# A change to a kernel

A Trainium2 kernel in Tile. Each change is traced through the code before it is run; then its result is given, and at the end why.

## The inputs

From the reference program:

~~~python
D_MODEL = 1024
BATCH = 1
SEQ = 256
DEPTH = 2
MEM_LEN = 256
D_RG = 1024
RG_BLOCKS = 4
RG_BLOCK = D_RG // RG_BLOCKS
RG_C = 8.0
CONV_W = 4
D_ML = 1024
ML_HEADS = 4
ML_HEAD_DIM = D_ML // ML_HEADS
ML_CHUNK = 128
D_XA = 1024
XA_HEADS = 4
XA_HEAD_DIM = D_XA // XA_HEADS
N_BRANCH = 3
N_IN = 2 * D_RG + 2 * D_ML + 2 * ML_HEADS + D_XA + N_BRANCH * D_MODEL
D_FF = 3584
N_EXPERTS = 8
TOP_K = 2
MOE_BLOCK = 128
N_DENSE = (DEPTH + 1) // 2
N_MOE = DEPTH // 2
EPS = 1e-6
kernel_name = "hybrid_rglru_mlstm_memxattn_moe"
~~~

The reference program's inputs, by name, type and shape:

~~~text
x: float32 [1, 256, 1024]
mem: float32 [1, 256, 1024]
norm_mix_g: float32 [2, 1024]
w_in: float32 [2, 1024, 8200]
conv_rg_w: float32 [2, 4, 1024]
conv_rg_b: float32 [2, 1024]
rg_w_a: float32 [2, 4, 256, 256]
rg_b_a: float32 [2, 1024]
rg_w_x: float32 [2, 4, 256, 256]
rg_b_x: float32 [2, 1024]
rg_lambda: float32 [2, 1024]
conv_ml_w: float32 [2, 4, 1024]
conv_ml_b: float32 [2, 1024]
ml_w_q: float32 [2, 4, 256, 256]
ml_w_k: float32 [2, 4, 256, 256]
ml_w_v: float32 [2, 4, 256, 256]
ml_b_i: float32 [2, 4]
ml_b_f: float32 [2, 4]
ml_norm_g: float32 [2, 1024]
mem_norm_g: float32 [2, 1024]
w_kv: float32 [2, 1024, 2048]
w_br_rg: float32 [2, 1024, 1024]
w_br_ml: float32 [2, 1024, 1024]
w_br_xa: float32 [2, 1024, 1024]
b_merge: float32 [2, 3072]
w_out: float32 [2, 1024, 1024]
norm_ffn_g: float32 [2, 1024]
ffn_w1: float32 [1, 1024, 3584]
ffn_w3: float32 [1, 1024, 3584]
ffn_w2: float32 [1, 3584, 1024]
router_w: float32 [1, 1024, 8]
router_b: float32 [1, 8]
moe_w1: float32 [1, 8, 1024, 3584]
moe_w3: float32 [1, 8, 1024, 3584]
moe_w2: float32 [1, 8, 3584, 1024]
final_norm_g: float32 [1024]
~~~

## The kernel

This version passes the check below. Parts that the changes do not touch are left out, as marked.

~~~python
from contextlib import ExitStack
import concourse.bass as bass
import concourse.tile as tile
from concourse import mybir
from concourse._compat import with_exitstack
F32 = mybir.dt.float32
F32R = mybir.dt.float32r
I32 = mybir.dt.int32
U32 = mybir.dt.uint32
AF = mybir.ActivationFunctionType
OP = mybir.AluOpType
AX = mybir.AxisListType
P = 128
T = 256
D = 1024
KB = D // P
L = 2
H = 4
HD = 256
FF = 3584
NF = FF // 512
NE = 8
EPS = 1e-6
BIG = 1.0e4
RAWS = 6
PARTS = 5
PAD = 128
WS_AT = (16, 48)
WM_AT = (0, 0)
EVERY = 3
AHEAD = ((1, 0, 0), (3, 0, 0), (1, 0, 1), (3, 0, 1), (2, 0, 0))
PER = 160
(V_NORM, V_RGW, V_RGB, V_BA, V_BX, V_LAM, V_MLW, V_MLB, V_MLG, V_MEMG, V_BM, V_FFN) = (
    0, 8, 40, 48, 56, 64, 72, 104, 112, 120, 128, 152)
V_FIN = L * PER
V_BI = V_FIN + 8
V_RB = V_BI + 8 * L
NV = V_RB + NE
C_ID, C_TS, C_TI, C_MB, C_IO = 0, 128, 256, 384, 512
NC_ = C_IO + T
S_Q, S_U, S_AX, S_AY, S_G, S_K, S_BR, S_OUT = 0, 2, 4, 6, 8, 14, 16, 22
@with_exitstack
def trunk(ctx, tc, xT, memT, vecs, consts, lin, linm, gif, bdw, rtw, f1, f3, f2, e1, e3, e2, out):
    nc = tc.nc
    cp = ctx.enter_context(tc.tile_pool(name="cp", bufs=1))
    up = ctx.enter_context(tc.tile_pool(name="up", bufs=10))
    wp = ctx.enter_context(tc.tile_pool(name="wp", bufs=2))
    gp = ctx.enter_context(tc.tile_pool(name="gp", bufs=2))
    sp = ctx.enter_context(tc.tile_pool(name="sp", bufs=2))
    pp = ctx.enter_context(tc.tile_pool(name="pp", bufs=4, space=bass.MemoryType.PSUM))
    seq = [0]
    st = None
    def nm(s):
        seq[0] += 1
        return f"{s}{seq[0]}"
    def view(t, shape, at):
        size = 1
        for n in shape[1:]:
            size *= n
        t = t[:, at:at + size]
        n = [0, 0] + list(shape[2:])
        if len(shape) == 3:
            return t.rearrange("p (a b) -> p a b", b=n[2])
        if len(shape) == 4:
            return t.rearrange("p (a c b) -> p a c b", c=n[2], b=n[3])
        return t
    def unit(dt=F32, shape=(P, KB, T), name="u"):
        return up.tile(list(shape), dt, tag="u", name=nm(name))
    def bank(tag="mm"):
        return pp.tile([P, 512], F32, tag=tag, name=nm(tag))
    def small(shape, tag, dt=F32, bufs=2):
        return sp.tile(list(shape), dt, tag=tag, name=nm(tag), bufs=bufs)
    def scr(shape, dt=F32):
        return small(shape, "t2", dt, bufs=3)
    act = nc.scalar.activation
    dve = nc.vector
    stt = nc.vector.scalar_tensor_tensor
    vec = cp.tile([P, NV], F32, name="vec")
    con = cp.tile([P, NC_], F32, name="con")
    x = cp.tile([P, KB, T], F32, name="x")
    ident = con[:, C_ID:C_ID + P]
    ones = cp.tile([P, P], F32, name="ones")
    def lcol(l, off, b):
        return vec[:, l * PER + off + b:l * PER + off + b + 1]
    def mm(o, lhsT, rhs, start, stop, **kw):
        nc.tensor.matmul(o, lhsT, rhs, start=start, stop=stop, **kw)
    def transpose(o, i):
        n = i.shape[0]
        nc.tensor.transpose(o, i, con[0:n, C_ID:C_ID + n])
    def passes(o, wh, wl, xh, xl, first, last, **kw):
        mm(o, wh, xh, first, False, **kw)
        mm(o, wh, xl, False, False, **kw)
        mm(o, wl, xh, False, last, **kw)
    def split(hi, lo, src):
        act(hi, src, AF.Copy)
        dve.tensor_sub(lo, src, hi.bitcast(F32))
    def wload(src):
        halves = []
        for hf in range(2):
            raw = wp.tile(list(src.shape)[1:], F32, tag="raw", name=nm("raw"), bufs=RAWS)
            nc.sync.dma_start(raw, src[hf])
            halves.append(raw)
        return halves
    def half(shape, tag, at):
        return view(wp.tile([P, 1024 + PAD], F32R, tag=tag, name=nm(tag), bufs=PARTS), shape, at)
    def wsplit(src, at):
        shape = list(src.shape)
        hi, lo = half(shape, "whi", at[0]), half(shape, "wlo", at[1])
        split(hi, lo, src)
        return hi, lo
    def gated(shape):
        return [gp.tile(list(shape), F32R, tag=tag, name=nm(tag), bufs=2) for tag in ("gh_", "gl_")]
    def ws_half(raw, xh, xl, ps):
        for h in range(2):
            wh, wl = wsplit(raw[:, h * 4:(h + 1) * 4], WS_AT)
            for j in range(2):
                for k in range(4):
                    kk = h * 4 + k
                    passes(ps[:, j * T:(j + 1) * T], wh[:, k, j * P:(j + 1) * P], wl[:, k, j * P:(j + 1) * P],
                           xh[:, kk], xl[:, kk], kk == 0 and j == 0, kk == KB - 1, skip_group_check=True)
    def ws_slab(src, xh, xl, done):
        raw = wload(src)
        for hf in range(2):
            ps = bank()
            ws_half(raw[hf], xh, xl, ps)
            done(hf * 2, ps)
    def wm_slab(src, xh, xl, done):
        raw = wload(src)
        pss = [bank(), bank()]
        for q in range(4):
            wh, wl = wsplit(raw[q // 2][:, (q % 2) * 2:(q % 2 + 1) * 2], WM_AT)
            for t in range(2):
                for k in range(2):
                    kk = q * 2 + k
                    passes(pss[t], xh[:, kk, t * P:(t + 1) * P], xl[:, kk, t * P:(t + 1) * P], wh[:, k], wl[:, k],
                           kk == 0, kk == KB - 1)
        for t in range(2):
            done(t, pss[t])
    def recip_sqrt(o, src, scale, shape):
        s = scr(shape)
        act(s, src, AF.Sqrt, bias=eps, scale=scale)
        dve.reciprocal(o, s)
    def rstd_of(src):
        sq = unit(name="sq")
        ps = bank("ax")
        for b in range(0, KB, 2):
            act(sq[:, b:b + 2], src[:, b:b + 2], AF.Square)
            dve.tensor_add(sq[:, b], sq[:, b], sq[:, b + 1])
            mm(ps[:, :T], ones, sq[:, b], b == 0, b == KB - 2)
        r = small((P, T), "rstd", bufs=1)
        recip_sqrt(r, ps[:, :T], 1.0 / D, (P, T))
        return r
    def norm_split(src, gcol):
        r = rstd_of(src)
        hi = unit(F32R, name="nh")
        lo = unit(F32R, name="nl")
        for b in range(KB):
            t = small((P, T), "nt", bufs=2)
            stt(t, src[:, b], gcol(b), r, op0=OP.mult, op1=OP.mult)
            split(hi[:, b], lo[:, b], t)
        return hi, lo
    def log1p(o, t, shape, tag):
# ... lines 163 to 170 left out
        for c in (15.0, 13.0, 11.0, 9.0, 7.0, 5.0, 3.0):
            stt(a, a, 1.0 / c, s2, op0=OP.add, op1=OP.mult)
        stt(o, a, 1.0, s, op0=OP.add, op1=OP.mult)
        dve.tensor_scalar_mul(o, o, 2.0)
    def mem_load(l):
        m = unit(name="mem")
        for b in range(0, KB, 4):
            nc.sync.dma_start(m[:, b:b + 4], memT[:, b:b + 4])
        return m
    def mem_split(l, m):
# ... lines 181 to 183 left out
        ps = bank("ax")
        for b in range(0, KB, 2):
            act(sq[:, b:b + 2], m[:, b:b + 2], AF.Square)
            for k in (b, b + 1):
                dve.tensor_scalar_mul(m[:, k], m[:, k], lcol(l, V_MEMG, k))
            split(mh[:, b:b + 2], ml[:, b:b + 2], m[:, b:b + 2])
            dve.tensor_add(sq[:, b], sq[:, b], sq[:, b + 1])
            mm(ps[:, :T], ones, sq[:, b], b == 0, b == KB - 2)
        r = small((P, T), "mrstd", bufs=1)
        recip_sqrt(r, ps[:, :T], 1.0 / D, (P, T))
        kT = unit(name="kT")
        v = unit(shape=(P, 2, D), name="v")
        rt = small((P, 2), "mrt", bufs=1)
        return mh, ml, r, rt, sq, kT, v
    def kv_slab(l, st, i):
        mh, ml, r, rt, sq, kT, v = st
        if i < 2:
            def done(b, ps):
                for j in range(2):
                    dve.tensor_mul(kT[:, i * 4 + b + j], ps[:, j * T:(j + 1) * T], r)
            ws_slab(lin[l, S_K + i], mh, ml, done)
            if i == 1:
                ps = bank("ax")
                for t in range(2):
                    for b in range(0, KB, 2):
                        mm(ps[:, t:t + 1], sq[:, b, t * P:(t + 1) * P], ones[:, 0:1], b == 0, b == KB - 2)
                recip_sqrt(rt, ps[:, 0:2], 1.0 / D, (P, 2))
        else:
            s = slice((i - 2) * 512, (i - 1) * 512)
            wm_slab(linm[l, i], mh, ml, lambda t, ps: act(v[:, t, s], ps, AF.Copy, scale=rt[:, t:t + 1]))
    def to_unit(dst, base):
        return lambda b, ps: act(dst[:, base + b:base + b + 2], ps.rearrange("p (b t) -> p b t", b=2), AF.Copy)
    def attention(l, kT, v, q, yh, yl):
        for h in range(H):
            ps = bank("ax")
# ... lines 219 to 221 left out
            ps3 = ps.rearrange("p (t m) -> p t m", t=2)
            mx = small((P, 2), "amx")
            dve.tensor_reduce(mx, ps3, op=OP.max, axis=AX.X)
            nb = small((P, 2), "anb")
            dve.tensor_scalar_mul(nb, mx, -1.0 / 16.0)
            p = scr((P, 2, T))
            sm = small((P, 2), "asm")
            for t in range(2):
                act(p[:, t], ps3[:, t], AF.Exp, bias=nb[:, t:t + 1], scale=1.0 / 16.0, accum_out=sm[:, t:t + 1])
            rs = small((P, 2), "ars")
            dve.reciprocal(rs, sm)
            for t in range(2):
                dve.tensor_scalar_mul(p[:, t], p[:, t], rs[:, t:t + 1])
            pt = bank("ax")
            for m in range(2):
                for t in range(2):
# ... lines 238 to 245 left out
    def conv(dst, src, l, wo, bo):
        for b in range(KB):
            act(dst[:, b], src[:, b], AF.Identity, bias=lcol(l, bo, b), scale=lcol(l, wo + 24, b))
            for k in (2, 1, 0):
                s = 3 - k
                stt(dst[:, b, s:], src[:, b, :T - s], lcol(l, wo + 8 * k, b), dst[:, b, s:], op0=OP.mult, op1=OP.add)
    def bd_load(i, l):
        raw = wp.tile([P, 4, 2, 256], F32, tag="raw", name=nm("raw"), bufs=RAWS)
        nc.sync.dma_start(raw, bdw[l, i])
        return raw
    def pair(src):
        hi, lo = gated((P, 2, T))
        split(hi, lo, src)
        return hi, lo
    def bd_cm(w, g, s):
        ps = bank("ax")
        for j in range(2):
            c = slice(j * P, (j + 1) * P)
            for ib in range(2):
                passes(ps[:, j * T:(j + 1) * T], w[0][:, g, ib, c], w[1][:, g, ib, c], s[0][:, ib], s[1][:, ib],
                       ib == 0, ib == 1)
        return ps
    def bd_tm(ps, w, g, s, t, j):
        tk = slice(t * P, (t + 1) * P)
        for ib in range(2):
            passes(ps[:, j * 256:(j + 1) * 256], s[0][:, ib, tk], s[1][:, ib, tk], w[0][:, g, ib], w[1][:, g, ib],
                   ib == 0, ib == 1)
    def rg_a(l):
        lam = vec[:, l * PER + V_LAM:l * PER + V_LAM + 8]
        n = small((P, 8), "lmn")
        t = small((P, 8), "lmt")
        o = small((P, 8), "lmo")
        stt(n, lam, -1.0, lam, op0=OP.mult, op1=OP.max)
        act(t, n, AF.Exp, scale=-1.0)
        log1p(o, t, (P, 8), "lp")
        dve.tensor_scalar(n, lam, -1.0, 0.0, op0=OP.mult, op1=OP.max)
        dve.tensor_add(o, o, n)
        dve.tensor_scalar_mul(o, o, 8.0)
        return o
    def rglru(l, ax):
# ... lines 286 to 303 left out
        act(a, r, AF.Exp, scale=-1.0)
# ... lines 305 to 313 left out
        return xc
    def rg_out(l, xc, ay, yh, yl):
        for s in (slice(0, 4), slice(4, 8)):
            dve.tensor_mul(xc[:, s], xc[:, s], ay[:, s])
            split(yh[:, s], yl[:, s], xc[:, s])
    def mlstm(l, u, zps, o, yh, yl):
# ... lines 320 to 330 left out
        act(t, n, AF.Exp, scale=-1.0)
        log1p(ls, t, (P, 2, H), "lz")
        stt(ls, zf, 0.0, ls, op0=OP.min, op1=OP.subtract)
# ... lines 334 to 345 left out
        M = small((4, 256), "zM", bufs=1)
# ... lines 347 to 354 left out
        pt = bank("ax")
# ... lines 356 to 361 left out
        act(em, em, AF.Exp, scale=-1.0)
# ... lines 363 to 409 left out
        WT = []
        pden = bank("ax")
        for c in range(2):
# ... lines 413 to 416 left out
            E = scr((P, H, P))
# ... lines 418 to 469 left out
        for b in range(0, KB, 2):
# ... lines 471 to 474 left out
            for j in range(2):
                g = lcol(l, V_MLG, b + j)
                act(yh[:, b + j], ps[:, j * T:(j + 1) * T], AF.Copy, scale=g)
                stt(yl[:, b + j], ps[:, j * T:(j + 1) * T], g, yh[:, b + j].bitcast(F32), op0=OP.mult, op1=OP.subtract)
    def merge(l, br, hh, hl, yh, yl, mg, first):
        for s in range(2):
            rg = wload(lin[l, S_G + 2 * br + s])
            rb = wload(lin[l, S_BR + 2 * br + s])
            for hf in range(2):
                b = s * 4 + hf * 2
                pg = bank()
                ws_half(rg[hf], hh, hl, pg)
                sg = scr((P, 2, T))
                for j in range(2):
                    act(sg[:, j], pg[:, j * T:(j + 1) * T], AF.Sigmoid, bias=lcol(l, V_BM + 8 * br, b + j))
                pb = bank()
                ws_half(rb[hf], yh, yl, pb)
                pb3 = pb.rearrange("p (b t) -> p b t", b=2)
                if first:
                    dve.tensor_mul(mg[:, b:b + 2], sg, pb3)
                else:
                    dve.tensor_mul(sg, sg, pb3)
                    dve.tensor_add(mg[:, b:b + 2], mg[:, b:b + 2], sg)
    def mixer(l, kv, hh, hl, before, after):
        u = unit(name="mu")
        for s in range(2):
            ws_slab(lin[l, S_U + s], hh, hl, to_unit(u, 4 * s))
        gw = small((P, KB, 8), "gw", bufs=1)
        nc.scalar.dma_start(gw, gif[l])
        gh = half((P, KB, P), "whi", WS_AT[0])
        gl = half((P, KB, P), "wlo", WS_AT[1])
        nc.gpsimd.memset(gh.bitcast(F32), 0.0)
        nc.gpsimd.memset(gl.bitcast(F32), 0.0)
        split(gh[:, :, 0:8], gl[:, :, 0:8], gw)
        zps = bank("ax")
        for k in range(KB):
            passes(zps[:, :T], gh[:, k], gl[:, k], hh[:, k], hl[:, k], k == 0, k == KB - 1)
        zT = small((8, T), "zrw", bufs=1)
        dve.tensor_copy(zT, zps[0:8, :T])
# ... lines 514 to 517 left out
        for s in range(2):
            ws_slab(lin[l, S_Q + s], hh, hl, to_unit(q, 4 * s))
        xh = unit(F32R, name="xah")
        xl = unit(F32R, name="xal")
        attention(l, kv[0], kv[1], q, xh, xl)
        o = unit(shape=(P, 2, D), name="o")
        for s in range(2):
            wm_slab(linm[l, s], hh, hl, lambda t, ps: act(o[:, t, s * 512:(s + 1) * 512], ps, AF.Sigmoid))
        mh = unit(F32R, name="mlh")
        ml = unit(F32R, name="mll")
        mlstm(l, u, zps, o, mh, ml)
        ax = unit(name="ax")
        for s in range(2):
            ws_slab(lin[l, S_AX + s], hh, hl, to_unit(ax, 4 * s))
        xc = rglru(l, ax)
        ay = unit(name="ay")
        for s in range(2):
            ws_slab(lin[l, S_AY + s], hh, hl, lambda b, ps: act(
                ay[:, s * 4 + b:s * 4 + b + 2], ps.rearrange("p (b t) -> p b t", b=2), AF.Gelu_apprx_tanh))
        mg = unit(name="mg")
        merge(l, 2, hh, hl, xh, xl, mg, True)
        rh = unit(F32R, name="rgh")
        rl = unit(F32R, name="rgl")
        rg_out(l, xc, ay, rh, rl)
        merge(l, 1, hh, hl, mh, ml, mg, False)
        merge(l, 0, hh, hl, rh, rl, mg, False)
        if l == 0:
            nonlocal st
# ... lines 546 to 548 left out
        for b in range(0, KB, 2):
            split(gh_[:, b:b + 2], gl_[:, b:b + 2], mg[:, b:b + 2])
        before(mg)
        raws = [wload(lin[l, S_OUT + s]) for s in range(2)]
        for b in range(0, KB, 2):
            ps = bank()
# ... lines 555 to 557 left out
    def ffn(l, hh, hl):
        ys = [bank("ax") for _ in range(4)]
        def second(c, gs):
            raw = wload(f2[c])
            for j in range(4):
                wh, wl = wsplit(raw[j // 2][:, j % 2], WS_AT)
                gh, gl = gs[j // 2]
                for d in range(KB):
                    o = ys[d // 2][:, (d % 2) * T:(d % 2 + 1) * T]
                    passes(o, wh[:, d * P:(d + 1) * P], wl[:, d * P:(d + 1) * P], gh[:, j % 2], gl[:, j % 2],
                           c == 0 and j == 0 and d % 2 == 0, c == NF - 1 and j == 3, skip_group_check=True)
        pend = None
        for c in range(NF):
            r1 = wload(f1[c])
            r3 = wload(f3[c])
            gs = []
            for hf in range(2):
                p1 = bank()
                ws_half(r1[hf], hh, hl, p1)
                s1 = scr((P, 512))
                act(s1, p1, AF.Silu)
                p3 = bank()
                ws_half(r3[hf], hh, hl, p3)
                dve.tensor_mul(s1, s1, p3)
                gh, gl = gated((P, 2, T))
                split(gh, gl, s1.rearrange("p (b t) -> p b t", b=2))
                gs.append((gh, gl))
            if pend is not None:
                second(*pend)
            pend = (c, gs)
        second(*pend)
        for d in range(0, KB, 2):
            dve.tensor_add(x[:, d:d + 2], x[:, d:d + 2], ys[d // 2].rearrange("p (b t) -> p b t", b=2))
    def moe_in(l):
        rw = small((P, KB, NE), "gw", bufs=1)
        nc.scalar.dma_start(rw, rtw)
        for b in range(KB):
            dve.tensor_scalar_mul(rw[:, b], rw[:, b], lcol(l, V_FFN, b))
# ... lines 596 to 598 left out
        def after(b0):
            for b in (b0, b0 + 1):
                for t in range(2):
                    tk = slice(t * P, (t + 1) * P)
                    transpose(xt[t][b // 4][:, (b % 4) * P:(b % 4 + 1) * P], x[:, b, tk])
                    mm(pl[:, t * NE:(t + 1) * NE], x[:, b, tk], rw[:, b], b == 0 and t == 0, b == KB - 1,
                       skip_group_check=True)
            if b0 % 4 == 2:
                for t in range(2):
                    jk = scr((P, 512))
                    act(jk, xt[t][b0 // 4], AF.Square, accum_out=ss[:, t, b0 // 4:b0 // 4 + 1])
        return pl, xt, ss, after
    def moe(l, pl, xt, ss):
        count = [0]
        ahead = {}
        comb = []
        def eload(w, e, c, every):
            if (w, e, c) in ahead:
                return ahead.pop((w, e, c))
            src = (e1, e2, e3)[w - 1][e, c]
            halves = []
            for hf in range(2):
                count[0] += 1
                shape = list(src.shape)[1:]
                if count[0] % every == 0:
                    raw = unit(shape=shape, name="rawu")
                else:
                    raw = wp.tile(shape, F32, tag="raw", name=nm("raw"), bufs=RAWS)
                nc.sync.dma_start(raw, src[hf])
                halves.append(raw)
            return halves
        for key in AHEAD:
            ahead[key] = eload(*key, 2)
        dve.tensor_add(ss[:, :, 0], ss[:, :, 0], ss[:, :, 1])
        r = small((P, 2), "mr", bufs=1)
        recip_sqrt(r, ss[:, :, 0], 1.0 / D, (P, 2))
        lg = small((P, 2, NE), "lg", bufs=1)
        v8 = small((P, 2, 8), "v8", bufs=1)
        i8 = small((P, 2, 8), "i8", U32, bufs=1)
        fi = small((P, 2, 8), "fi", bufs=1)
        rb = vec[:, V_RB:V_RB + NE]
        for t in range(2):
            stt(lg[:, t], pl[:, t * NE:(t + 1) * NE], r[:, t:t + 1], rb, op0=OP.mult, op1=OP.add)
            dve.max(v8[:, t], lg[:, t])
            dve.max_index(i8[:, t], v8[:, t], lg[:, t])
        dve.tensor_copy(fi, i8)
        mask = small((P, 2, NE), "mk", bufs=1)
        ge = small((P, 2, NE), "ge", bufs=1)
        o1 = small((P, 2, NE), "o1", bufs=1)
        io = con[:, C_IO:C_IO + NE]
        for t in range(2):
            dve.tensor_scalar(mask[:, t], io, fi[:, t, 0:1], None, op0=OP.is_equal)
            dve.tensor_scalar(o1[:, t], io, fi[:, t, 1:2], None, op0=OP.is_equal)
        dve.tensor_add(mask, mask, o1)
        pc = bank()
        ts_ = con[:, C_TS:C_TS + P]
        mm(pc[:, 0:16], ts_, mask.rearrange("p t e -> p (t e)"), True, False, skip_group_check=True)
        mm(pc[:, 8:16], ones, mask[:, 0], False, True, skip_group_check=True)
        pm = small((P, 2, NE), "pm", bufs=1)
        stt(pm, pc[:, 0:16].rearrange("p (t e) -> p t e", t=2), 1.0, mask, op0=OP.add, op1=OP.mult)
        dve.tensor_scalar_add(pm, pm, -1.0)
        hth = unit(F32R, (P, 2, D), "hth")
        htl = unit(F32R, (P, 2, D), "htl")
        for t in range(2):
            for g in range(2):
                o = slice(g * 512, (g + 1) * 512)
                act(hth[:, t, o], xt[t][g], AF.Copy, scale=r[:, t:t + 1])
                stt(htl[:, t, o], xt[t][g], r[:, t:t + 1], hth[:, t, o].bitcast(F32), op0=OP.mult, op1=OP.subtract)
        gt = small((P, 2, 2), "gt", bufs=1)
        gd = small((P, 2, 1), "gd", bufs=1)
# ... lines 669 to 673 left out
        for t in range(2):
            dve.tensor_sub(ge[:, t], mask[:, t], o1[:, t])
            dve.tensor_scalar_mul(ge[:, t], ge[:, t], gt[:, t, 0:1])
            stt(ge[:, t], o1[:, t], gt[:, t, 1:2], ge[:, t], op0=OP.mult, op1=OP.add)
        def select(sel, e, t, base):
            dve.tensor_scalar(sel, con[:, C_IO + base:C_IO + base + P], pm[:, t, e:e + 1], None, op0=OP.is_equal)
        def counts():
            pc = bank()
            for t in range(2):
                mm(pc[:, 0:8], ones, mask[:, t], t == 0, t == 1)
            cnt = small((P, 16), "cnt", bufs=1)
            cnti = small((P, 16), "cnti", I32, bufs=1)
            dve.tensor_copy(cnt[:, 0:8], pc[:, 0:8])
            dve.tensor_reduce(cnt[:, 8:9], cnt[:, 0:8], op=OP.max, axis=AX.X)
            dve.tensor_copy(cnti[:, 0:9], cnt[:, 0:9])
            return cnti
        def gather(pr):
            sel = scr((P, 2, 2, P), F32R)
            for t in range(2):
                for j in range(2):
                    select(sel[:, t, j], 2 * pr + j, t, 0)
            xh = unit(F32R, (P, KB, 256), "Xh")
            xl = unit(F32R, (P, KB, 256), "Xl")
            for b in range(0, KB, 2):
                ps = bank()
                for j in range(2):
                    o = ps[:, j * 256:(j + 1) * 256]
                    for n, src in enumerate((hth, htl)):
                        for t in range(2):
                            mm(o, src[:, t, (b + j) * P:(b + j + 1) * P], sel[:, t].rearrange("p e c -> p (e c)"),
                               n == 0 and t == 0, n == 1 and t == 1)
                for j in range(2):
                    o = ps[:, j * 256:(j + 1) * 256]
                    g = lcol(l, V_FFN, b + j)
                    act(xh[:, b + j], o, AF.Copy, scale=g)
                    stt(xl[:, b + j], o, g, xh[:, b + j].bitcast(F32), op0=OP.mult, op1=OP.subtract)
            return xh, xl, sel
        def scatter(pr, sel):
            sT = small((P, 2, T), "selT", F32R, bufs=1)
            gs = small((P, 2), "gs")
            ps = bank()
            pg = bank()
            for j in range(2):
                for t in range(2):
                    transpose(ps[:, j * T + t * P:j * T + (t + 1) * P], sel[:, t, j].bitcast(F32))
                for t in range(2):
                    mm(pg[:, j:j + 1], sel[:, t, j].bitcast(F32), ge[:, t, 2 * pr + j:2 * pr + j + 1], t == 0, t == 1)
            act(sT, ps.rearrange("p (e t) -> p e t", e=2), AF.Copy)
            dve.tensor_copy(gs, pg[:, 0:2])
            return sT, gs
        def wm(raw, xh, xl, cs, ps):
            for q in range(4):
                wh, wl = wsplit(raw[q // 2][:, (q % 2) * 2:(q % 2 + 1) * 2], WM_AT)
                for k in range(2):
                    kk = q * 2 + k
                    passes(ps, xh[:, kk, cs], xl[:, kk, cs], wh[:, k], wl[:, k], kk == 0, kk == KB - 1)
        def second(e, c, gT, ys, sc):
            raw = eload(2, e, c, EVERY)
            gh, gl = gT
            for j in range(4):
                wh, wl = wsplit(raw[j // 2][:, j % 2], WM_AT)
                for n in range(2):
                    passes(ys[n], gh[:, j], gl[:, j], wh[:, n * 512:(n + 1) * 512], wl[:, n * 512:(n + 1) * 512],
                           c == 0 and j == 0, c == NF - 1 and j == 3)
            if c == NF - 1:
                comb.append((e, ys, sc))
        def combine(e, ys, sc):
            sT, gs = sc
            yu = unit(F32R, (P, 2, 2, 512))
            yh, yl = yu[:, 0], yu[:, 1]
            for n in range(2):
                yg = scr((P, 512))
                dve.tensor_scalar_mul(yg, ys[n], gs[:, e % 2:e % 2 + 1])
                split(yh[:, n], yl[:, n], yg)
            for d in range(0, KB, 2):
                ps = bank()
                for j in range(2):
                    n, q = divmod(d + j, 4)
                    o = ps[:, j * T:(j + 1) * T]
                    mm(o, yl[:, n, q * P:(q + 1) * P], sT[:, e % 2], True, False)
                    mm(o, yh[:, n, q * P:(q + 1) * P], sT[:, e % 2], False, True)
                dve.tensor_add(x[:, d:d + 2], x[:, d:d + 2], ps.rearrange("p (b t) -> p b t", b=2))
        pend = sc = None
        X = gather(0)
        for e in range(NE):
            if e % 2 == 0 and e:
                X = Xn
            xh, xl, sel = X
            cs = slice((e % 2) * P, (e % 2 + 1) * P)
            ys = None
            for c in range(NF):
                r1 = eload(1, e, c, EVERY)
                r3 = eload(3, e, c, EVERY)
                p1 = bank()
                wm(r1, xh, xl, cs, p1)
                s1 = scr((P, 512))
                act(s1, p1, AF.Silu)
                p3 = bank()
                wm(r3, xh, xl, cs, p3)
                dve.tensor_mul(s1, s1, p3)
                if pend is not None:
                    second(*pend)
                if c == 1 and comb:
                    combine(*comb.pop())
                if c == 0:
                    ys = [bank("ax"), bank("ax")]
                if c == 2 and e % 2 == 0:
                    sc = scatter(e // 2, sel)
                if c == 4 and e % 2 == 1 and e < NE - 1:
                    Xn = gather(e // 2 + 1)
                if c == 2 and e == 0:
                    cnti = counts()
                pt = bank()
                for j in range(4):
                    transpose(pt[:, j * P:(j + 1) * P], s1[:, j * P:(j + 1) * P])
                gh, gl = gated((P, 4, P))
                split(gh, gl, pt.rearrange("p (j c) -> p j c", j=4))
                pend = (e, c, (gh, gl), ys, sc)
        second(*pend)
        combine(*comb.pop())
        def overflow(e):
            s2 = scr((P, 2, P), F32R)
            for t in range(2):
                select(s2[:, t], e, t, P)
            x2 = unit(shape=(P, KB, P))
            for b in range(0, KB, 4):
                ps = bank("ax")
                for j in range(4):
                    o = ps[:, j * P:(j + 1) * P]
                    for n, src in enumerate((hth, htl)):
                        for t in range(2):
                            mm(o, src[:, t, (b + j) * P:(b + j + 1) * P], s2[:, t], n == 0 and t == 0, n == 1 and t == 1)
                for j in range(4):
                    dve.tensor_scalar_mul(x2[:, b + j], ps[:, j * P:(j + 1) * P], lcol(l, V_FFN, b + j))
            s2T = scr((P, T))
            ps = bank("ax")
            for t in range(2):
                transpose(ps[:, t * P:(t + 1) * P], s2[:, t].bitcast(F32))
            for t in range(2):
                mm(ps[:, T:T + 1], s2[:, t].bitcast(F32), ge[:, t, e:e + 1], t == 0, t == 1)
            g2 = small((P, 1), "g2", bufs=1)
            dve.tensor_copy(s2T, ps[:, 0:T])
            dve.tensor_copy(g2, ps[:, T:T + 1])
            ys = [bank("ax"), bank("ax")]
            for c in range(NF):
                r1 = wload(e1[e, c])
                r3 = wload(e3[e, c])
                r2 = wload(e2[e, c])
                p1 = bank()
                p3 = bank()
                for raw, o in ((r1, p1), (r3, p3)):
                    for k in range(KB):
                        mm(o, x2[:, k], raw[k // 4][:, k % 4], k == 0, k == KB - 1)
                s1 = scr((P, 512))
                act(s1, p1, AF.Silu)
                dve.tensor_mul(s1, s1, p3)
                pt = bank()
                for j in range(4):
                    transpose(pt[:, j * P:(j + 1) * P], s1[:, j * P:(j + 1) * P])
                gT = scr((P, 4, P))
                dve.tensor_copy(gT, pt.rearrange("p (j c) -> p j c", j=4))
                for j in range(4):
                    for n in range(2):
                        mm(ys[n], gT[:, j], r2[j // 2][:, j % 2, n * 512:(n + 1) * 512], c == 0 and j == 0, c == NF - 1 and j == 3)
            yo = unit(shape=(P, D))
            for n in range(2):
                dve.tensor_scalar_mul(yo[:, n * 512:(n + 1) * 512], ys[n], g2)
            for d in range(0, KB, 2):
                ps = bank()
                for j in range(2):
                    mm(ps[:, j * T:(j + 1) * T], yo[:, (d + j) * P:(d + j + 1) * P], s2T, True, True)
                dve.tensor_add(x[:, d:d + 2], x[:, d:d + 2], ps.rearrange("p (b t) -> p b t", b=2))
        mx = nc.values_load(cnti[0:1, 8:9], min_val=0, max_val=T)
        with tc.If(mx > P):
            for e in range(NE):
                ce = nc.values_load(cnti[0:1, e:e + 1], min_val=0, max_val=T)
                with tc.If(ce > P):
                    overflow(e)
    eps = sp.tile([P, PAD], F32, name="eps", tag="eps", bufs=1)[:, 0:1]
    dve.memset(eps, EPS)
    dve.memset(ones, 1.0)
    nc.sync.dma_start(vec, vecs)
    m = mem_load(0)
    st = mem_split(0, m)
    kv_slab(0, st, 0)
    nc.sync.dma_start(x, xT)
    nc.sync.dma_start(con, consts)
    hh, hl = norm_split(x, lambda b: lcol(0, V_NORM, b))
    for i in range(1, 4):
        kv_slab(0, st, i)
    kv = st[5:]
    for l in range(L):
        if l == 1:
            hh, hl = norm_split(x, lambda b: lcol(l, V_NORM, b))
            kv_slab(1, st, 2)
            kv_slab(1, st, 3)
        if l == 0:
            mixer(l, kv, hh, hl, lambda mg: None, lambda b: None)
        else:
            hold = []
            def before(mg):
                warm = small((P, 2), "warm", bufs=1)
                act(warm, mg[:, 0, 0:2], AF.Sqrt, bias=eps, scale=0.0)
                hold.extend(moe_in(1))
            mixer(l, kv, hh, hl, before, lambda b: hold[3](b))
        if l == 0:
            hh, hl = norm_split(x, lambda b: lcol(0, V_FFN, b))
            kv_slab(1, st, 0)
            kv_slab(1, st, 1)
            ffn(0, hh, hl)
            kv = st[5:]
        else:
            moe(1, *hold[:3])
    y = unit(name="y")
    r = rstd_of(x)
    for b in range(KB):
        stt(y[:, b], x[:, b], vec[:, V_FIN + b:V_FIN + b + 1], r, op0=OP.mult, op1=OP.mult)
        if b % 2:
            (nc.sync if b % 4 == 1 else nc.scalar).dma_start(out[:, b - 1:b + 1], y[:, b - 1:b + 1])
_SHAPE = (1, T, D)
def _lay(inputs):
    import numpy as np
    a = {k: np.asarray(v) for k, v in inputs.items()}
    f = np.float32
    def cm(m):
        return np.ascontiguousarray(m.T.reshape(KB, P, -1).transpose(1, 0, 2))
    def cols(v):
        return v.reshape(-1, P).T
    def ws(w):
        n = w.shape[1] // 512
        return w.reshape(KB, P, n, 2, 256).transpose(2, 3, 1, 0, 4)
    def wm(w):
        n = w.shape[1] // 512
        return w.reshape(2, 4, P, n, 512).transpose(3, 0, 2, 1, 4)
    def wd(w):
        n = w.shape[0] // 512
        return w.reshape(n, 2, 2, P, D).transpose(0, 1, 3, 2, 4)
    vs = []
    for l in range(L):
        for k in ("norm_mix_g", "conv_rg_w", "conv_rg_b", "rg_b_a", "rg_b_x", "rg_lambda", "conv_ml_w", "conv_ml_b",
                  "ml_norm_g", "mem_norm_g", "b_merge", "norm_ffn_g"):
            vs.append(cols(a[k][l].reshape(-1)))
    vs.append(cols(a["final_norm_g"]))
    rows = [x for l in range(L) for x in (a["ml_b_i"][l], a["ml_b_f"][l])] + [a["router_b"][0]]
    vs.append(np.broadcast_to(np.concatenate(rows)[None], (P, 8 * L + NE)))
    vecs = np.ascontiguousarray(np.concatenate(vs, 1))
    i = np.arange(P)
    consts = np.concatenate([
        np.eye(P, dtype=f), (i[:, None] < i[None]).astype(f), (i[:, None] <= i[None]).astype(f),
        np.where(i[:, None] <= i[None], 0.0, BIG).astype(f), np.broadcast_to(np.arange(T, dtype=f)[None], (P, T))], 1)
    lin, linm, gif, bdw = [], [], [], []
    for l in range(L):
        w, kv = a["w_in"][l], a["w_kv"][l]
        lin.append(np.concatenate([ws(m) for m in (
            w[:, 4104:5128], w[:, 2048:3072], w[:, 0:1024], w[:, 1024:2048], w[:, 5128:8200], kv[:, :D],
            a["w_br_rg"][l], a["w_br_ml"][l], a["w_br_xa"][l], a["w_out"][l])], 0))
        linm.append(np.concatenate([wm(w[:, 3072:4096]), wm(kv[:, D:])], 0))
        gif.append(w[:, 4096:4104].reshape(KB, P, 8).transpose(1, 0, 2))
        bdw.append(np.stack([a[k][l].reshape(4, 2, P, 256).transpose(2, 0, 1, 3) for k in (
            "rg_w_a", "rg_w_x", "ml_w_q", "ml_w_k", "ml_w_v")]))
    c = np.ascontiguousarray
    return {
        "xT": cm(a["x"][0]), "memT": cm(a["mem"][0]), "vecs": vecs, "consts": c(consts), "lin": np.stack(lin),
        "linm": np.stack(linm), "gif": np.stack(gif), "bdw": np.stack(bdw),
        "rtw": c(a["router_w"][0].reshape(KB, P, NE).transpose(1, 0, 2)),
        "f1": c(ws(a["ffn_w1"][0])), "f3": c(ws(a["ffn_w3"][0])), "f2": c(wd(a["ffn_w2"][0])),
        "e1": np.stack([wm(m) for m in a["moe_w1"][0]]), "e3": np.stack([wm(m) for m in a["moe_w3"][0]]),
        "e2": np.stack([wd(m) for m in a["moe_w2"][0]]),
    }
def kernel(**inputs):
    import numpy as np
    import concourse.bacc as bacc
    from concourse.bass_utils import run_bass_kernel_spmd
    arrays = _lay(inputs)
    nc = bacc.Bacc("TRN2", target_bir_lowering=False, num_devices=1, dynamic_dma_scratch_size=8192)
    args = [nc.dram_tensor(k, v.shape, mybir.dt.from_np(v.dtype), kind="ExternalInput").ap() for k, v in arrays.items()]
    args.append(nc.dram_tensor("out", (P, KB, T), F32, kind="ExternalOutput").ap())
    with tile.TileContext(nc) as tc:
        trunk(tc, *args)
    r = run_bass_kernel_spmd(nc, [arrays], core_ids=[0])
    y = np.asarray(r.results[0]["out"])
    return np.ascontiguousarray(y.transpose(1, 0, 2).reshape(D, T).T).reshape(_SHAPE)
~~~

## The check

Each version is built for the chip and then run in the instruction-level simulator with its race detector on. The run must end, and the outputs must be finite and agree with the reference within bounds. A version can fail by a data race, a semaphore race, a deadlock, NaN or inf, wrong values, a read of memory that it has not written, or a refusal by the build. The simulator fills memory that was never written with NaN and refuses most reads of bytes that still belong to an earlier tile. Tile gives a tile its slot at its first write; tiles of one tag take their slots in the order in which the code first writes them, while other ready work may be reordered; a deadlock over slots is found when the kernel is built.

## Change 1, to the kernel above

~~~diff
--- before.py
+++ after.py
@@ -40,7 +40,7 @@
 NC_ = C_IO + T
 S_Q, S_U, S_AX, S_AY, S_G, S_K, S_BR, S_OUT = 0, 2, 4, 6, 8, 14, 16, 22
 @with_exitstack
-def trunk(ctx, tc, xT, memT, vecs, consts, lin, linm, gif, bdw, rtw, f1, f3, f2, e1, e3, e2, out):
+def trunk(ctx, tc, xT, memT, vecs, consts, lin, linm, gif, bdw, rtw, f1, f3, f2, e1, e3, e2, fing, out):
     nc = tc.nc
     cp = ctx.enter_context(tc.tile_pool(name="cp", bufs=1))
     up = ctx.enter_context(tc.tile_pool(name="up", bufs=10))
@@ -80,6 +80,7 @@
     x = cp.tile([P, KB, T], F32, name="x")
     ident = con[:, C_ID:C_ID + P]
     ones = cp.tile([P, P], F32, name="ones")
+    gfin = cp.tile([P, D], F32, name="gfin")
     def lcol(l, off, b):
         return vec[:, l * PER + off + b:l * PER + off + b + 1]
     def mm(o, lhsT, rhs, start, stop, **kw):
@@ -629,6 +630,7 @@
             return halves
         for key in AHEAD:
             ahead[key] = eload(*key, 2)
+        nc.scalar.dma_start(gfin, fing)
         dve.tensor_add(ss[:, :, 0], ss[:, :, 0], ss[:, :, 1])
         r = small((P, 2), "mr", bufs=1)
         recip_sqrt(r, ss[:, :, 0], 1.0 / D, (P, 2))
@@ -737,14 +739,17 @@
                            c == 0 and j == 0, c == NF - 1 and j == 3)
             if c == NF - 1:
                 comb.append((e, ys, sc))
+        def gated_split(e, ys, gs):
+            yu = unit(F32R, (P, 2, 2, 512))
+            yh, yl = yu[:, 0], yu[:, 1]
+            g = gs[:, e % 2:e % 2 + 1]
+            for n in range(2):
+                act(yh[:, n], ys[n], AF.Copy, scale=g)
+                stt(yl[:, n], ys[n], g, yh[:, n].bitcast(F32), op0=OP.mult, op1=OP.subtract)
+            return yh, yl
         def combine(e, ys, sc):
             sT, gs = sc
-            yu = unit(F32R, (P, 2, 2, 512))
-            yh, yl = yu[:, 0], yu[:, 1]
-            for n in range(2):
-                yg = scr((P, 512))
-                dve.tensor_scalar_mul(yg, ys[n], gs[:, e % 2:e % 2 + 1])
-                split(yh[:, n], yl[:, n], yg)
+            yh, yl = gated_split(e, ys, gs)
             for d in range(0, KB, 2):
                 ps = bank()
                 for j in range(2):
@@ -753,6 +758,34 @@
                     mm(o, yl[:, n, q * P:(q + 1) * P], sT[:, e % 2], True, False)
                     mm(o, yh[:, n, q * P:(q + 1) * P], sT[:, e % 2], False, True)
                 dve.tensor_add(x[:, d:d + 2], x[:, d:d + 2], ps.rearrange("p (b t) -> p b t", b=2))
+        def tokens(t, tag):
+            accs = [bank(tag), bank(tag)]
+            for b in range(KB):
+                mm(accs[b // 4][:, (b % 4) * P:(b % 4 + 1) * P], x[:, b, t * P:(t + 1) * P], ident, b % 4 == 0, False,
+                   is_transpose=True, skip_group_check=True)
+            return accs
+        def last(e, ys, sc, accs):
+            sT, gs = sc
+            yh, yl = gated_split(e, ys, gs)
+            for n in range(2):
+                for y in (yh, yl):
+                    for t in range(2):
+                        mm(accs[t][n], sT[:, e % 2, t * P:(t + 1) * P], y[:, n], False, y is yl, skip_group_check=True)
+        def finish(accs):
+            fs = small((P, 2, 2), "mss", bufs=1)
+            for n in range(2):
+                for t in range(2):
+                    jk = scr((P, 512))
+                    act(jk, accs[t][n], AF.Square, accum_out=fs[:, t, n:n + 1])
+            y = unit(shape=(P, 2, D), name="y")
+            for t in range(2):
+                fr = small((P, 1), "fr")
+                dve.tensor_add(fr, fs[:, t, 0:1], fs[:, t, 1:2])
+                recip_sqrt(fr, fr, 1.0 / D, (P, 1))
+                for n in range(2):
+                    o = slice(n * 512, (n + 1) * 512)
+                    stt(y[:, t, o], accs[t][n], fr, gfin[:, o], op0=OP.mult, op1=OP.mult)
+                    (nc.sync if n == 0 else nc.scalar).dma_start(out[t, :, o], y[:, t, o])
         pend = sc = None
         X = gather(0)
         for e in range(NE):
@@ -789,8 +822,14 @@
                 gh, gl = gated((P, 4, P))
                 split(gh, gl, pt.rearrange("p (j c) -> p j c", j=4))
                 pend = (e, c, (gh, gl), ys, sc)
+                if e == NE - 1 and c == 3:
+                    early = tokens(0, "ax")
+        warm = small((P, 2), "warm", bufs=1)
+        act(warm, s1[:, 0:2], AF.Sqrt, bias=eps, scale=0.0)
         second(*pend)
-        combine(*comb.pop())
+        accs = early, tokens(1, "mm")
+        last(*comb.pop(), accs)
+        finish(accs)
         def overflow(e):
             s2 = scr((P, 2, P), F32R)
             for t in range(2):
@@ -814,7 +853,7 @@
             g2 = small((P, 1), "g2", bufs=1)
             dve.tensor_copy(s2T, ps[:, 0:T])
             dve.tensor_copy(g2, ps[:, T:T + 1])
-            ys = [bank("ax"), bank("ax")]
+            yo = unit(shape=(P, D))
             for c in range(NF):
                 r1 = wload(e1[e, c])
                 r3 = wload(e3[e, c])
@@ -827,28 +866,30 @@
                 s1 = scr((P, 512))
                 act(s1, p1, AF.Silu)
                 dve.tensor_mul(s1, s1, p3)
-                pt = bank()
+                pt = bank("ax")
                 for j in range(4):
                     transpose(pt[:, j * P:(j + 1) * P], s1[:, j * P:(j + 1) * P])
                 gT = scr((P, 4, P))
                 dve.tensor_copy(gT, pt.rearrange("p (j c) -> p j c", j=4))
-                for j in range(4):
-                    for n in range(2):
-                        mm(ys[n], gT[:, j], r2[j // 2][:, j % 2, n * 512:(n + 1) * 512], c == 0 and j == 0, c == NF - 1 and j == 3)
-            yo = unit(shape=(P, D))
-            for n in range(2):
-                dve.tensor_scalar_mul(yo[:, n * 512:(n + 1) * 512], ys[n], g2)
-            for d in range(0, KB, 2):
-                ps = bank()
-                for j in range(2):
-                    mm(ps[:, j * T:(j + 1) * T], yo[:, (d + j) * P:(d + j + 1) * P], s2T, True, True)
-                dve.tensor_add(x[:, d:d + 2], x[:, d:d + 2], ps.rearrange("p (b t) -> p b t", b=2))
+                for n in range(2):
+                    ps = bank("ax")
+                    cols = slice(n * 512, (n + 1) * 512)
+                    for j in range(4):
+                        mm(ps, gT[:, j], r2[j // 2][:, j % 2, cols], j == 0, j == 3)
+                    if c == 0:
+                        dve.tensor_scalar_mul(yo[:, cols], ps, g2)
+                    else:
+                        stt(yo[:, cols], ps, g2, yo[:, cols], op0=OP.mult, op1=OP.add)
+            for t in range(2):
+                for n in range(2):
+                    mm(accs[t][n], s2T[:, t * P:(t + 1) * P], yo[:, n * 512:(n + 1) * 512], False, True, skip_group_check=True)
         mx = nc.values_load(cnti[0:1, 8:9], min_val=0, max_val=T)
         with tc.If(mx > P):
             for e in range(NE):
                 ce = nc.values_load(cnti[0:1, e:e + 1], min_val=0, max_val=T)
                 with tc.If(ce > P):
                     overflow(e)
+            finish(accs)
     eps = sp.tile([P, PAD], F32, name="eps", tag="eps", bufs=1)[:, 0:1]
     dve.memset(eps, EPS)
     dve.memset(ones, 1.0)
@@ -884,12 +925,6 @@
             kv = st[5:]
         else:
             moe(1, *hold[:3])
-    y = unit(name="y")
-    r = rstd_of(x)
-    for b in range(KB):
-        stt(y[:, b], x[:, b], vec[:, V_FIN + b:V_FIN + b + 1], r, op0=OP.mult, op1=OP.mult)
-        if b % 2:
-            (nc.sync if b % 4 == 1 else nc.scalar).dma_start(out[:, b - 1:b + 1], y[:, b - 1:b + 1])
 _SHAPE = (1, T, D)
 def _lay(inputs):
     import numpy as np
@@ -939,17 +974,18 @@
         "f1": c(ws(a["ffn_w1"][0])), "f3": c(ws(a["ffn_w3"][0])), "f2": c(wd(a["ffn_w2"][0])),
         "e1": np.stack([wm(m) for m in a["moe_w1"][0]]), "e3": np.stack([wm(m) for m in a["moe_w3"][0]]),
         "e2": np.stack([wd(m) for m in a["moe_w2"][0]]),
+        "fing": c(np.broadcast_to(a["final_norm_g"][None], (P, D))),
     }
 def kernel(**inputs):
     import numpy as np
     import concourse.bacc as bacc
     from concourse.bass_utils import run_bass_kernel_spmd
     arrays = _lay(inputs)
-    nc = bacc.Bacc("TRN2", target_bir_lowering=False, num_devices=1, dynamic_dma_scratch_size=8192)
+    nc = bacc.Bacc("TRN2", target_bir_lowering=False, num_devices=1, dynamic_dma_scratch_size=2048)
     args = [nc.dram_tensor(k, v.shape, mybir.dt.from_np(v.dtype), kind="ExternalInput").ap() for k, v in arrays.items()]
-    args.append(nc.dram_tensor("out", (P, KB, T), F32, kind="ExternalOutput").ap())
+    args.append(nc.dram_tensor("out", (2, P, D), F32, kind="ExternalOutput").ap())
     with tile.TileContext(nc) as tc:
         trunk(tc, *args)
     r = run_bass_kernel_spmd(nc, [arrays], core_ids=[0])
     y = np.asarray(r.results[0]["out"])
-    return np.ascontiguousarray(y.transpose(1, 0, 2).reshape(D, T).T).reshape(_SHAPE)
+    return y.reshape(_SHAPE)
~~~

### Trace

**Step 1. The hunks in order.**
- `trunk` gains the argument `fing` before `out`.
- `gfin` is a new `[P, D]` F32 tile in pool `cp`.
- `moe` loads it with `nc.scalar.dma_start(gfin, fing)`.
- `gated_split` replaces the `yg` scratch path in `combine`; it touches `ys` (tag "ax"), one "u" unit and `gs`.
- `tokens`, `last` and `finish` are new: two "ax" and two "mm" banks, tags "mss", "fr", "t2", "u", and DMAs to `out[t, :, o]`.
- The expert loop calls `tokens(0, "ax")` at e=7, c=3. After the loop come a "warm" Sqrt, `tokens(1, "mm")`, `last` and `finish`.
- `overflow` takes "ax" banks for `pt` and `ps`, sums into `yo` and adds into `accs`; `finish(accs)` repeats inside the If.
- The old output stage is removed. `out` becomes (2, P, D), `fing` joins the arrays, and the DMA scratch falls from 8192 to 2048.

**Step 2. Arguments and layout.** The array dict ends `"e1"`, `"e3"`, `"e2"`, `"fing"`, then `out` is appended. The signature ends `e1, e3, e2, fing, out`, so they match. `fing` is broadcast to (128, 1024), the shape of `gfin`. `out[t, p, :]` is token 128t+p, and `y.reshape(1, 256, 1024)` yields that order. This closes.

**Step 3. SBUF space.** `gfin` costs 4096 bytes per partition and the scratch returns 6144. "fr" adds two tiny slots. "warm" exists already. "mss" is either the tag of `ss` in a left-out line or a new 16-byte tile. `finish`'s `y` is 2·1024·4 = 8192 bytes, exactly one "u" unit (8·256·4). Net growth is negative. Does any DMA need the software rings? Every printed `dma_start` is issued from sync or scalar, and gpsimd only does memsets. The Trainium skill's DMA page says only GpSimd's software path uses the SBUF descriptor rings. No pressure on the scratch is visible.

**Step 4. "ax" banks, four of them, at e=7.**
- c=0: `second(6, 6, …)` finishes the `ys` of expert 6, and the tiles for expert 7 are only named.
- c=1: `second(7, 0)` writes `ys7` (two banks), then `combine` reads `ys6` and frees two banks.
- c=3: `tokens(0, "ax")` first-writes two banks, so 2+2 = 4.

Does anything else ask for "ax" before `last`? `scatter` needs even e, `gather` needs e < 7, `counts` needs e = 0, and all use "mm". So `early` gets the banks of `ys6` and no wait cycle forms.

**Step 5. Is `x` complete when it is transposed?** The last update of `x` in the loop is `combine` for e=6 at c=1 of e=7, before c=3 in program order. Tile tracks the read after write. Expert 7 then goes to `accs`, not `x`, through `last(*comb.pop(), accs)`. `comb` holds only expert 7 then, since expert 6 was popped at c=1.

**Step 6. Written bits in `accs`.** For b=0, `start` is true: the bank's bits clear and columns 0–127 are written. For b=1..3, `start` is false onto clear bits in columns 128–511, so they overwrite. b=4 starts the second bank; b=7 ends it. Do these transposes set the bits, so that `last` adds rather than replaces? The skill's PSUM page reports that an fp32 transpose did set them, and that the never-accumulating behaviour belongs to 1- and 2-byte elements. `x` and `ident` are F32. All 512 columns are therefore set. In `last` every matmul has `start` False, so it adds onto x. No later `start` hits these banks while they are held. The open group with `stop` False is covered by `skip_group_check=True`.

**Step 7. Shapes of the accumulation.** In `tokens`, `lhsT = x[:, b, t*P:(t+1)*P]` is [channel, token] and `rhs` is the identity, giving [token, channel] at column (b%4)·128 of bank b//4. In `last`, `lhsT = sT[:, 1, 128 tokens]` is [slot, token] and `y[:, n]` is [slot, 512], giving [token, 512] in `accs[t][n]`. `yh` and `yl` together carry the gated fp32 value, and the 0/1 selection is exact. `accs = early, tokens(1, "mm")` indexes as [t][n]. Correct.

**Step 8. `gated_split` operands.** ScalarE reads PSUM `ys[n]` with a per-partition scale. DVE then reads one PSUM tensor, the scalar `g` and an SBUF tensor. One PSUM tensor input is legal. The DVE instruction needs `yh`, so it follows the ScalarE read of that bank. All tiles start at partition 0.

**Step 9. `finish`.** Four Squares write every element of `fs`: t in 0..1, n in 0..1. `fr` is the sum of the two halves; `recip_sqrt(fr, fr, …)` writes a scratch before the reciprocal overwrites `fr`. `gfin` was loaded at the start of `moe`. The `stt` for t waits for `fr`, hence for both Squares of t, so ScalarE and VectorE do not meet in a bank. `y` is wholly written in the ranges each DMA sends.

**Step 10. The warm activation.** `s1` is the c=6 tile, fully written by Silu and the multiply. With `scale=0.0` the result is sqrt(eps), finite. `s1` is merely held in "t2" until this read; the next "t2" request is in `finish`.

**Step 11. "mm" banks after the loop.** `tokens(1, "mm")` needs two of four; p1, p3 and `pt` of c=6 have readers already written earlier. `second` uses none.

**Step 12. `overflow`.** `accs` holds two banks per tag. "mm" gives p1 and p3; Silu and the multiply free them each trip. "ax" gives two slots to `ps`, `pt`, `ps`, `ps`, each evacuated before more are needed. Does the slot choice have to skip held banks? Tile allocates from a free pool, so it can. "t2": `s2T` stays live, `s1` and `gT` take the other two, and `s2` is dead before the loop. `yo` is written at c=0, then accumulated at c=1..6, and finally added with `start` False. The sums are right.

**Step 13. The second write of `out`.** If the branch is taken, `out` is written twice, each half on the same queue. The skill does not order two DMAs by queue, so order depends on Tile tracking `out`. With 512 assignments over 8 experts the mean is 64, and the branch needs more than 128. This remains possible but conditional.

**Step 14. Forecast.** No certain fault was found. The riskiest new access is the accumulation of `last` onto transposed data; it rests on the single `b % 4 == 0` start per bank and on fp32 transposes setting bits. Residual doubts are the builder's treatment of `is_transpose` with `start` False and the double store. A pass is expected.

Verdict before the run: it passes the check (chance of passing: 83 in 100).

### Result

The version passed the check. It also gave the right result on a Trainium2 chip.

## Why change 1 passed

A near version deadlocked:

~~~text
DeadlockException: Deadlock detected!
Tile u3320_19051 (needed by I-19032, BassTileConditionalBlock from kernel.py::840) is waiting for a slot of tag 'u' of pool 'up' (bufs=10); only 4 of that tag's slots are held (by Xh2975_17596, Xl2976_17597, hth1480_11417, htl1481_11418), but this control-flow block can't start until as many are free as its body uses.
If the tiles on a line above must be live at the same time, raise bufs= for their tag or give some of them another tag.
  line 983, in kernel: with tile.TileContext(nc) as tc:
~~~

From that version to this one (the hunks that bear on the fault; one other is left out):

~~~diff
--- before.py
+++ after.py
@@ -784,63 +787,4 @@
                     stt(y[:, t, o], accs[t][n], fr, gfin[:, o], op0=OP.mult, op1=OP.mult)
                     (nc.sync if n == 0 else nc.scalar).dma_start(out[t, :, o], y[:, t, o])
-        def overflow(e):
-            s2 = scr((P, 2, P), F32R)
-            for t in range(2):
-                select(s2[:, t], e, t, P)
-            x2 = unit(shape=(P, KB, P))
-            for b in range(0, KB, 4):
-                ps = bank("ax")
-                for j in range(4):
-                    o = ps[:, j * P:(j + 1) * P]
-                    for n, src in enumerate((hth, htl)):
-                        for t in range(2):
-                            mm(o, src[:, t, (b + j) * P:(b + j + 1) * P], s2[:, t], n == 0 and t == 0, n == 1 and t == 1)
-                for j in range(4):
-                    dve.tensor_scalar_mul(x2[:, b + j], ps[:, j * P:(j + 1) * P], lcol(l, V_FFN, b + j))
-            s2T = scr((P, T))
-            ps = bank("ax")
-            for t in range(2):
-                transpose(ps[:, t * P:(t + 1) * P], s2[:, t].bitcast(F32))
-            for t in range(2):
-                mm(ps[:, T:T + 1], s2[:, t].bitcast(F32), ge[:, t, e:e + 1], t == 0, t == 1)
-            g2 = small((P, 1), "g2", bufs=1)
-            dve.tensor_copy(s2T, ps[:, 0:T])
-            dve.tensor_copy(g2, ps[:, T:T + 1])
-            ys = [bank("ax"), bank("ax")]
-            for c in range(NF):
-                r1 = wload(e1[e, c])
-                r3 = wload(e3[e, c])
-                r2 = wload(e2[e, c])
-                p1 = bank()
-                p3 = bank()
-                for raw, o in ((r1, p1), (r3, p3)):
-                    for k in range(KB):
-                        mm(o, x2[:, k], raw[k // 4][:, k % 4], k == 0, k == KB - 1)
-                s1 = scr((P, 512))
-                act(s1, p1, AF.Silu)
-                dve.tensor_mul(s1, s1, p3)
-                pt = bank()
-                for j in range(4):
-                    transpose(pt[:, j * P:(j + 1) * P], s1[:, j * P:(j + 1) * P])
-                gT = scr((P, 4, P))
-                dve.tensor_copy(gT, pt.rearrange("p (j c) -> p j c", j=4))
-                for j in range(4):
-                    for n in range(2):
-                        mm(ys[n], gT[:, j], r2[j // 2][:, j % 2, n * 512:(n + 1) * 512], c == 0 and j == 0, c == NF - 1 and j == 3)
-            yo = unit(shape=(P, D))
-            for n in range(2):
-                dve.tensor_scalar_mul(yo[:, n * 512:(n + 1) * 512], ys[n], g2)
-            for d in range(0, KB, 2):
-                ps = bank()
-                for j in range(2):
-                    mm(ps[:, j * T:(j + 1) * T], yo[:, (d + j) * P:(d + j + 1) * P], s2T, True, True)
-                dve.tensor_add(x[:, d:d + 2], x[:, d:d + 2], ps.rearrange("p (b t) -> p b t", b=2))
-        def rest():
-            mx = nc.values_load(cnti[0:1, 8:9], min_val=0, max_val=T)
-            with tc.If(mx > P):
-                for e in range(NE):
-                    ce = nc.values_load(cnti[0:1, e:e + 1], min_val=0, max_val=T)
-                    with tc.If(ce > P):
-                        overflow(e)
         pend = sc = None
         X = gather(0)
@@ -851,6 +795,4 @@
             cs = slice((e % 2) * P, (e % 2 + 1) * P)
             ys = None
-            if e == NE - 1:
-                rest()
             for c in range(NF):
                 r1 = eload(1, e, c, EVERY)
@@ -881,10 +823,72 @@
                 split(gh, gl, pt.rearrange("p (j c) -> p j c", j=4))
                 pend = (e, c, (gh, gl), ys, sc)
-                if e == NE - 1 and c == 4:
+                if e == NE - 1 and c == 3:
                     early = tokens(0, "ax")
         warm = small((P, 2), "warm", bufs=1)
         act(warm, s1[:, 0:2], AF.Sqrt, bias=eps, scale=0.0)
         second(*pend)
-        last(*comb.pop(), (early, tokens(1, "mm")))
+        accs = early, tokens(1, "mm")
+        last(*comb.pop(), accs)
+        finish(accs)
+        def overflow(e):
+            s2 = scr((P, 2, P), F32R)
+            for t in range(2):
+                select(s2[:, t], e, t, P)
+            x2 = unit(shape=(P, KB, P))
+            for b in range(0, KB, 4):
+                ps = bank("ax")
+                for j in range(4):
+                    o = ps[:, j * P:(j + 1) * P]
+                    for n, src in enumerate((hth, htl)):
+                        for t in range(2):
+                            mm(o, src[:, t, (b + j) * P:(b + j + 1) * P], s2[:, t], n == 0 and t == 0, n == 1 and t == 1)
+                for j in range(4):
+                    dve.tensor_scalar_mul(x2[:, b + j], ps[:, j * P:(j + 1) * P], lcol(l, V_FFN, b + j))
+            s2T = scr((P, T))
+            ps = bank("ax")
+            for t in range(2):
+                transpose(ps[:, t * P:(t + 1) * P], s2[:, t].bitcast(F32))
+            for t in range(2):
+                mm(ps[:, T:T + 1], s2[:, t].bitcast(F32), ge[:, t, e:e + 1], t == 0, t == 1)
+            g2 = small((P, 1), "g2", bufs=1)
+            dve.tensor_copy(s2T, ps[:, 0:T])
+            dve.tensor_copy(g2, ps[:, T:T + 1])
+            yo = unit(shape=(P, D))
+            for c in range(NF):
+                r1 = wload(e1[e, c])
+                r3 = wload(e3[e, c])
+                r2 = wload(e2[e, c])
+                p1 = bank()
+                p3 = bank()
+                for raw, o in ((r1, p1), (r3, p3)):
+                    for k in range(KB):
+                        mm(o, x2[:, k], raw[k // 4][:, k % 4], k == 0, k == KB - 1)
+                s1 = scr((P, 512))
+                act(s1, p1, AF.Silu)
+                dve.tensor_mul(s1, s1, p3)
+                pt = bank("ax")
+                for j in range(4):
+                    transpose(pt[:, j * P:(j + 1) * P], s1[:, j * P:(j + 1) * P])
+                gT = scr((P, 4, P))
+                dve.tensor_copy(gT, pt.rearrange("p (j c) -> p j c", j=4))
+                for n in range(2):
+                    ps = bank("ax")
+                    cols = slice(n * 512, (n + 1) * 512)
+                    for j in range(4):
+                        mm(ps, gT[:, j], r2[j // 2][:, j % 2, cols], j == 0, j == 3)
+                    if c == 0:
+                        dve.tensor_scalar_mul(yo[:, cols], ps, g2)
+                    else:
+                        stt(yo[:, cols], ps, g2, yo[:, cols], op0=OP.mult, op1=OP.add)
+            for t in range(2):
+                for n in range(2):
+                    mm(accs[t][n], s2T[:, t * P:(t + 1) * P], yo[:, n * 512:(n + 1) * 512], False, True, skip_group_check=True)
+        mx = nc.values_load(cnti[0:1, 8:9], min_val=0, max_val=T)
+        with tc.If(mx > P):
+            for e in range(NE):
+                ce = nc.values_load(cnti[0:1, e:e + 1], min_val=0, max_val=T)
+                with tc.If(ce > P):
+                    overflow(e)
+            finish(accs)
     eps = sp.tile([P, PAD], F32, name="eps", tag="eps", bufs=1)[:, 0:1]
     dve.memset(eps, EPS)
~~~

The place that could most easily break is the conditional block. Its `overflow` takes `x2` and `yo` under tag "u", and `finish` adds `y`. The passing version writes `with tc.If(mx > P):` after the expert loop and after the first `finish(accs)`. The last readers of `xh, xl`, the `wm(...)` calls of the last trip, then come before it. Of the big units only `hth` and `htl` must stay, because `overflow` reads them.

The near version called `rest()` at `e == NE - 1`, before `for c in range(NF)`. The message names that block's wait and the holders: Xh, Xl, hth, htl. Xh and Xl cannot be released there, since the later `wm` calls of the same expert still read them. The rule comes from the message: the block cannot start until as many slots are free as its body uses. Six of ten were not enough. How the builder counts the body's need is not printed, so the exact shortfall is only likely.

Moving the block makes overflow run after the stores. Hence `overflow` adds into `accs` with start False, and `finish(accs)` repeats inside the If.

The trace in hindsight. The forecast was right. Steps 4, 6 and 12 decided it: the "ax" count of 2+2, one start per bank on `b % 4 == 0`, and the overflow body's banks. Step 12 counted "mm", "ax" and "t2" for that body but not tag "u" or the block's demand for free slots, the risk the near run shows. Step 3 left "mss" open between a hidden tag and a new one, and step 12 relied on the free pool.

The result settles that the builder accepts `is_transpose` with start False and that the sum is right on the chip for the inputs run. Step 13's double store is in the passing version; no run shown is known to take that branch.

To carry over. When a Tile conditional block is placed or moved, count for each tag its body uses the slots held by tiles written before the block that are still read in it or after it. As the message puts it, the near version's block can't start until as many slots are free as its body uses; in the passing version `hth` and `htl`, which the body reads, stay held and the block still starts.
